# A change to a kernel

A Trainium2 kernel in raw Bass. Each change is traced through the code before it is run; then its result is given, and at the end why.

## The inputs

From the reference program:

~~~python
D_MODEL = 2048
BATCH = 1
SEQ = 256
DEPTH = 1
N_MIXERS = 2
N_META = 16
CONV_WIDTH = 31
HEAD_DIM = 64
N_HEADS = D_MODEL // HEAD_DIM
N_KV_HEADS = N_HEADS // 8
GROUP = N_HEADS // N_KV_HEADS
WINDOW = 128
BLOCK = 128
N_BUCKETS = 32
MAX_DISTANCE = 128
D_FF = ((8 * D_MODEL + 3 * 256 - 1) // (3 * 256)) * 256
QKV_WIDTH = (N_HEADS + 2 * N_KV_HEADS) * HEAD_DIM
RMS_EPS = 1e-6
LN_EPS = 1e-5
NEG_INF = -1e30
CHUNK = 64
FOX_HEADS = 8
FOX_HEAD_DIM = 128
FOX_WIDTH = FOX_HEADS * FOX_HEAD_DIM
Q_BLOCK = 128
FORGET_BIAS_INIT = 3.0
POOL_WINDOWS = (2, 4, 8, 16)
POOL_GROUPS = len(POOL_WINDOWS)
POOL_WIDTH = 1024
POOL_GROUP_DIM = POOL_WIDTH // POOL_GROUPS
N_BRANCHES = 2
IN_SPLITS = (
    FOX_WIDTH,
    2 * FOX_WIDTH,
    3 * FOX_WIDTH,
    3 * FOX_WIDTH + FOX_HEADS,
    3 * FOX_WIDTH + FOX_HEADS + POOL_WIDTH,
)
IN_COLS = 3 * FOX_WIDTH + FOX_HEADS + POOL_WIDTH + N_BRANCHES * D_MODEL
PEER_HEADS = 8
PEER_KEYS = 128
PEER_EXPERTS = PEER_KEYS * PEER_KEYS
def setup_inputs(seed=0):
    out = dict(first_inputs(seed))
    for name, value in second_inputs(seed + 1).items():
        if name != "x":
            out[name + "_2"] = value
    return out
def setup_inputs(seed=0):
    import zlib
    import numpy as np
    out = dict(_drawn_inputs(seed))
    spreads = {}
    factors = {'norm_ffn_post': 3.568,
     'norm1_g_2': 5.072,
     'q_norm_g_2': 8.0,
     'k_norm_g_2': 22.011,
     'pool_scale_2': 17.574,
     'norm2_g_2': 30.344}
    for name, (base, spread) in spreads.items():
        noise = np.random.default_rng([zlib.crc32(name.encode()), seed]).standard_normal(out[name].shape)
        drawn = base * np.exp(spread * noise) if base else spread * noise
        out[name] = jnp.asarray(drawn.astype(out[name].dtype))
    for name, factor in factors.items():
        out[name] = (out[name] * factor).astype(out[name].dtype)
    return out
~~~

## The kernel

This version passes the check below. Parts that the changes do not touch are left out, as marked.

~~~python
from contextlib import ExitStack, contextmanager
import numpy as np
import concourse.bass as bass
from concourse import mybir
D = 2048
T, META = 256, 16
TT = T // 128
KT = D // 128
L = META + T
FF = 5632
TAPS = 31
HEADS, HD = 8, 128
POOL_W = 1024
POOL_WINDOWS = (2, 4, 8, 16)
# ... lines 15 to 20 stand in the diff
PANELS = [("w_in", 32), ("w_out", 16), ("ffn", 132), ("qk", 16), ("pin", 8), ("v", 8),
          ("merge", 48), ("w_out_2", 16), ("query", 16)]
NPANELS = sum(n for _, n in PANELS)
COLUMNS = [("g_mix", KT), ("b_a", KT), ("b_g", KT), ("w_dw", KT * TAPS), ("b_dw", KT), ("ln_g", KT),
           ("ln_b", KT), ("g_ffn", KT), ("g_norm1", KT), ("g_q", 1), ("g_k", 1), ("pool_scale", 8)]
COL = {}
# ... lines 27 to 33 left out
    full, empty = signals.pop("full", {}), signals.pop("empty", {})
# ... lines 35 to 43 left out
PER_ROUND = {
# ... lines 45 to 65 left out
    "merged": per_round(merged_hi=4, act=4),
    "w_out_2": per_round(used=4, full={0: 1}, empty=each((0, 1))),
    "post_2": per_round(ssq=1, ms=1, root=1, rstd=1, xs=TT, evac=8, xn=TT, full=each(BANKS8), empty=each(BANKS8)),
    "query": per_round(used=4, full=each((0, 1, 2)), empty=each(range(4))),
# ... lines 70 to 75 stand in the diff
    def after(self, key, k):
        base = self.base.get(key, 0)
        assert isinstance(base, int) or self.low.get(key, 0) + k > 0, (key, k)
        return base + k
# ... lines 80 to 90 left out
        self.base = {**start, **{key: start.get(key, 0) + times * k for key, k in per.items()}}
        self.low = {**low, **{key: low.get(key, 0) + times * k for key, k in per.items()}}
    def past(self, stage, times=1):
        for key, k in PER_ROUND[stage].items():
            self.base[key] = self.base.get(key, 0) + times * k
            self.low[key] = self.low.get(key, 0) + times * k
# ... lines 97 to 103 stand in the diff
    K = 1024
    at = (nc.sbuf_base + 63) // 64 * 64
    names = set()
    def place(name, shape, offset, dt=f32):
        assert name not in names
        names.add(name)
        return nc.alloc_sbuf_tensor_at(name, shape, dt, offset=offset)
    def keep(name, shape, dt=f32):
        nonlocal at
# ... lines 113 to 124 stand in the diff
    fb = keep("s_forget_bias", [128, HEADS])
    stat = keep("s_stat", [128, 8])
    fg = keep("s_forget", [128, 6, TT * HEADS])
    cq = keep("s_cq", [128, TT * HEADS])
# ... lines 129 to 132 left out
    xres = keep("s_xres", [128, TT, D])
    ring0 = at
    raw = [keep(f"s_raw{i}", [128, 2048]) for i in range(4)]
    w_hi = [keep(f"s_w_hi{i}", [128, 2048], f32r) for i in range(2)]
    w_lo = [keep(f"s_w_lo{i}", [128, 2048], f32r) for i in range(2)]
    a_hi = keep("s_a_hi", [128, KT, L], f32r)
    a_lo = keep("s_a_lo", [128, KT, L], f32r)
    S = at
# ... lines 141 to 177 left out
    merged = place("s_merged", [128, KT, T], S + 0)
    gate1 = place("s_gate1", [128, 4, T], S + 33 * K)
    xn = place("s_xn", [128, TT, D], S + 0)
    g2_row = place("s_g2_row", [128, D], S + 33 * K)
# ... lines 182 to 226 stand in the diff
            return ctx.enter_context(nc.semaphore(name))
        raw_loaded = [sem(f"raw_loaded{i}") for i in range(4)]
        hi_ready = sem("hi_ready")
        split_ready = sem("split_ready")
        xs_late_ready = sem("xs_late_ready")
        panel_used = sem("panel_used")
        bank_full = [sem(f"bank_full{b}") for b in range(8)]
        bank_empty = [sem(f"bank_empty{b}") for b in range(8)]
        dve_passed = sem("dve_passed")
        dve_step = sem("dve_step")
        pool_step = sem("pool_step")
# ... lines 238 to 256 left out
        counts_ready = sem("counts_ready")
        z_step, z_ln, logf_ready = sem("z_step"), sem("z_ln"), sem("logf_ready")
        qsq_ready, qkn_ready = sem("qsq_ready"), sem("qkn_ready")
        lfb_ready = sem("lfb_ready")
# ... lines 261 to 267 stand in the diff
        v_loaded = [sem(f"v_loaded{i}") for i in range(NV)]
        dot_ready, gelu_ready, hid_ready = sem("dot_ready"), sem("gelu_ready"), sem("hid_ready")
        spread_ready, v_used = sem("spread_ready"), sem("v_used")
        acc_done, out_ready, stored = sem("acc_done"), sem("out_ready"), sem("stored")
# ... lines 272 to 275 left out
        def _(sp):
            sp.dma_start(meta_sb[:, :], meta).then_inc(meta_loaded, 16)
            for t in range(TT):
                sp.dma_start(xres[:, t, :], x[t * 128:(t + 1) * 128, :]).then_inc(x_loaded[t], 16)
            sp.dma_start(cols[:, :], columns).then_inc(cols_loaded, 16)
            for s in range(4):
                sp.dma_start(raw[s][:, :], stream[s]).then_inc(raw_loaded[s], 16)
            panels = stream.rearrange("(q s) p n -> q s p n", s=4)
            with sp.Fori(1, NPANELS // 4) as q:
                for s in range(4):
# ... lines 286 to 295 stand in the diff
            pool.memset(ident[:, :], 0.0).then_inc(pool_step, 1)
            pool.memset(ones[:, :], 1.0).then_inc(pool_step, 1)
# ... lines 298 to 304 stand in the diff
            pool.affine_select(out=tri_ones[:, :], in_=tri_ones[:, :], compare_op=ALU.is_ge, fill=0.0,
                               base=0, pattern=[[1, 256]], channel_multiplier=-1).then_inc(const_ready, 1)
            pool.affine_select(out=causal[:, :], in_=causal[:, :], compare_op=ALU.is_ge, fill=MASKED,
                               base=0, pattern=[[-1, 128]], channel_multiplier=1).then_inc(const_ready, 1)
            for row, src in ((bout_row, b_out), (gmix_row, g_mix_post), (gffn_row, g_ffn_post)):
                pool.dma_start(row[:, :], src.partition_broadcast(128)).then_inc(rows_loaded, 16)
            pool.dma_start(wf_raw[:, :, :], w_forget).then_inc(small_loaded, 16)
            pool.dma_start(fb[:, :], forget_bias.partition_broadcast(128)).then_inc(small_loaded, 16)
            pool.dma_start(group_sb[:, :, :, :], group_w).then_inc(small_loaded, 16)
            def step(ins):
                ins.then_inc(pool_step, 1)
                n.base["pool_step"] += 1
            def link(ins):
                step(ins)
                pool.wait_ge(pool_step, n.base["pool_step"])
# ... lines 320 to 324 left out
            for g, w in enumerate(POOL_WINDOWS):
                src, s = pin[:, 2 * g:2 * g + 2, :], 1
                own = src
                for k in range(g + 1):
# ... lines 329 to 331 left out
                    src, s = dst, 2 * s
                early = slice(PADP, PADP + w - 1)
                late = slice(PADP + w - 1, PADP + T)
                some = mixed[:, 2 * g:2 * g + 2, :]
                step(pool.tensor_scalar(some[:, :, w - 1:], src[:, :, late], 1.0 / w, None, ALU.mult))
                link(pool.tensor_tensor(some[:, :, 0:w - 1], src[:, :, early],
                                        inv_count[:, 0:w - 1].unsqueeze(1).to_broadcast([128, 2, w - 1]), ALU.mult))
                pool.tensor_tensor(some, some, own[:, :, PADP:], ALU.subtract).then_inc(mixed_ready, 1)
# ... lines 340 to 361 stand in the diff
                if k >= LAG:
                    gather_v(k - LAG)
        @block.scalar
        def _(act):
# ... lines 366 to 368 left out
            def split_hi(c):
                s = (c + 1) % 4
                act.wait_ge(raw_loaded[s], n.after("quad", (c + 1) // 4 + 1) * 16)
                act.wait_ge(panel_used, n.after("used", c))
                act.activation(w_hi[s % 2][:, :], raw[s][:, :], ACT.Copy).then_inc(hi_ready, 1)
# ... lines 374 to 395 left out
            with n.rounds(act, "norm0"):
# ... lines 397 to 399 left out
                act.activation(sq[0:META, 0:8, :].rearrange("p a t -> p (a t)"), meta_sb[:, :], ACT.Square,
                               accum_out=stat[0:META, 2:3])
# ... lines 402 to 407 left out
                act.activation(xs0[:, 0, :], xres[:, 0, :], ACT.Copy, scale=stat[:, 4:5]).then_inc(xs_ready, 1)
                act.activation(meta_sb[:, :], meta_sb[:, :], ACT.Copy, scale=stat[0:META, 6:7]).then_inc(xs_ready, 1)
# ... lines 410 to 417 left out
            with n.rounds(act, "w_in", 4) as i:
                for j in range(4):
                    wait(act, bank_empty[2 * j], n.after(f"empty{2 * j}", 0))
                    act.wait_ge(panel_used, n.after("used", 2 * j + 2))
                    act.activation(sig[:, j, :], bank[2 * j + 1][:, 0:L], ACT.Sigmoid,
                                   bias=cols[:, bass.ds(i * 4 + (COL["b_g"] + j), 1)]).then_inc(bank_empty[2 * j + 1], 1)
# ... lines 424 to 529 left out
            def exponentials():
                with n.rounds(act, "softmax"):
                    act.wait_ge(negmax_ready, n.after("negmax", 1))
                    for h in range(HEADS):
                        act.activation(lg0[:, h, :], lg0[:, h, :], ACT.Exp, bias=negmax[:, h:h + 1],
                                       accum_out=den[:, h:h + 1])
                        ins = act.activation(lg1[:, h, :], lg1[:, h, :], ACT.Exp, bias=negmax[:, HEADS + h:HEADS + h + 1],
                                             accum_out=den[:, HEADS + h:HEADS + h + 1])
# ... lines 538 to 570 left out
            with n.rounds(act, "gates_1"):
                for r in range(HEADS // 2):
                    with n.rounds(act, "heads"):
                        for e in range(2):
                            act.wait_ge(bank_full[e], n.after(f"full{e}", 1))
                            act.activation(pts[:, e, :], bank[e][:, 0:384], ACT.Copy).then_inc(bank_empty[e], 1)
                        split_hi(r)
                        for e in range(2):
                            act.wait_ge(bank_full[2 + e], n.after(f"full{2 + e}", 1))
                            act.activation(at_hi[:, 2 * r + e, :], bank[2 + e][:, 0:T], ACT.Copy).then_inc(evac_hi, 1)
# ... lines 581 to 596 left out
            with n.rounds(act, "merged"):
                act.wait_ge(part_ready, n.after("part", 0))
                for g in range(4):
                    act.activation(a_hi[:, 4 * g:4 * g + 4, 0:T], merged[:, 4 * g:4 * g + 4, :], ACT.Copy).then_inc(merged_hi, 1)
# ... lines 601 to 603 left out
            with n.rounds(act, "post_2"):
# ... lines 605 to 608 left out
                for t in range(TT):
                    act.activation(xs[:, t, :], xres[:, t, :], ACT.Copy, scale=stat[:, 4 + t:5 + t]).then_inc(xs_ready, 1)
# ... lines 611 to 631 left out
            with n.rounds(act, "keys"):
                for t in range(TT):
                    for b in range(4):
                        if t == b == 0:
                            continue
                        act.wait_ge(bank_full[4 * t + b], n.after(f"full{4 * t + b}", 1))
                        act.activation(score[:, t * PH + 2 * b:t * PH + 2 * b + 2, :].rearrange("p h k -> p (h k)"),
# ... lines 639 to 650 stand in the diff
                act.wait_ge(hid_ready, g + 1)
                wait(act, v_used, g + 1 - NW)
                for s in range(4):
                    for q in range(4):
                        own = slice(q * Q, (q + 1) * Q)
# ... lines 656 to 671 stand in the diff
            n = Counts()
            def col(name, k):
                return cols[:, COL[name] + k:COL[name] + k + 1]
            def step(ins):
                ins.then_inc(dve_step, 1)
                n.base["dve_step"] = n.base.get("dve_step", 0) + 1
            def settled(back=0):
                dve.wait_ge(dve_step, n.base["dve_step"] - back)
            def link(ins):
                step(ins)
                settled()
# ... lines 683 to 714 left out
            with n.rounds(dve, "norm0"):
# ... lines 716 to 718 left out
                dve.tensor_scalar(xs0[:, 1, :], xres[:, 1, :], stat[:, 5:6], None, ALU.mult).then_inc(xs_late_ready, 1)
                dve.wait_ge(cols_loaded, 16)
                for t, b in DVE_BANKS:
                    dve.wait_ge(bank_full[4 * t + b], n.after(f"full{4 * t + b}", 1))
                    gains = cols[:, COL["g_mix"] + 4 * b:COL["g_mix"] + 4 * b + 4].unsqueeze(2).to_broadcast([128, 4, 128])
                    dve.tensor_tensor(a_f[:, 4 * b:4 * b + 4, META + t * 128:META + (t + 1) * 128], four_tiles(4 * t + b), gains,
                                      ALU.mult).then_inc(bank_empty[4 * t + b], 1)
                dve.wait_ge(panel_used, n.after("used", 1))
                gains = cols[:, COL["g_mix"]:COL["g_mix"] + KT].unsqueeze(2).to_broadcast([128, KT, META])
                dve.tensor_tensor(a_f[:, :, 0:META], bank[0][:, 0:KT * META].rearrange("p (k m) -> p k m", k=KT), gains,
                                  ALU.mult).then_inc(bank_empty[0], 1)
                link(dve.memset(cvg[:, :, 0:TAPS - 1], 0.0))
            def glu(i, j):
                dve.wait_ge(panel_used, n.after("used", 2 * j + 2))
                dve.wait_ge(bank_empty[2 * j + 1], n.after(f"empty{2 * j + 1}", 1))
                dve.scalar_tensor_tensor(cvg[:, j, TAPS - 1:], bank[2 * j][:, 0:L],
                                         cols[:, bass.ds(i * 4 + (COL["b_a"] + j), 1)], sig[:, j, :],
                                         ALU.add, ALU.mult).then_inc(bank_empty[2 * j], 1)
# ... lines 737 to 929 left out
            def branches(i):
# ... lines 931 to 950 left out
                for j in range(4):
                    dve.wait_ge(bank_empty[4 + j], n.after(f"empty{4 + j}", 1))
                    dve.tensor_tensor(merged_tile(j), merged_tile(j), gate1[:, j, :], ALU.add).then_inc(part_ready, 1)
                dve.wait_ge(part_ready, n.after("part", 4))
            with n.rounds(dve, "gates_0"):
                with n.rounds(dve, "pool"):
                    split_lo(0)
                    split_lo(1)
                    with n.rounds(dve, "softmax"):
                        dve.wait_ge(exp_ready, n.after("exp", 1))
                        link(dve.reciprocal(den[:, :], den[:, :]))
                        dve.tensor_tensor(lg0[:, :, :], lg0[:, :, :], den[:, 0:HEADS].unsqueeze(2).to_broadcast([128, HEADS, 128]),
                                          ALU.mult).then_inc(prob_ready, 1)
                        dve.tensor_tensor(lg1[:, :, :], lg1[:, :, :], den[:, HEADS:].unsqueeze(2).to_broadcast([128, HEADS, 256]),
                                          ALU.mult).then_inc(prob_ready, 1)
# ... lines 966 to 986 left out
            with n.rounds(dve, "merged"):
                for g in range(4):
                    dve.wait_ge(merged_hi, n.after("merged_hi", g + 1))
                    dve.tensor_tensor(a_lo[:, 4 * g:4 * g + 4, 0:T], merged[:, 4 * g:4 * g + 4, :],
                                      a_hi[:, 4 * g:4 * g + 4, 0:T].bitcast(f32), ALU.subtract).then_inc(act_ready, 1)
            with n.rounds(dve, "w_out_2", 4) as i:
                for c in range(4):
                    split_lo(c)
                for t in range(TT):
                    if t == 0:
                        dve.wait_ge(bank_full[0], n.after("full0", 1))
                    else:
                        dve.wait_ge(panel_used, n.after("used", 4))
                    dst = xres[:, t, bass.ds(i * 512, 512)]
                    dve.tensor_tensor(dst, dst, bank[t][:, :], ALU.add).then_inc(bank_empty[t], 1)
            with n.rounds(dve, "post_2"):
# ... lines 1003 to 1005 left out
                for t in range(TT):
                    dve.wait_ge(xs_ready, n.after("xs", t + 1))
                    dve.tensor_tensor(xn[:, t, :], xs[:, t, :], g2_row[:, :], ALU.mult).then_inc(xn_ready, 1)
# ... lines 1009 to 1014 left out
            def sixteen(values, indices, src, rest):
                apart()
                link(dve.max(values[:, 0:8], src))
                apart()
                step(dve.max_index(indices[:, 0:8], values[:, 0:8], src))
                link(dve.match_replace(rest, values[:, 0:8], src, LOWEST))
                apart()
                link(dve.max(values[:, 8:16], rest))
# ... lines 1023 to 1034 stand in the diff
                link(dve.tensor_tensor(grid, val[:, 0:TOPK].unsqueeze(2).to_broadcast(square),
                                       val[:, TOPK:].unsqueeze(1).to_broadcast(square), ALU.add))
                sixteen(top[:, :], pos[:, :], cand[:, :], cand_rest[:, :])
                dve.tensor_scalar(gsum[:, 0:1], top[:, 0:1], -1.0, None, ALU.mult).then_inc(gate_max, 1)
            def pairs_experts(th):
                link(dve.tensor_scalar(pos1[:, :], pos[:, :], 4, None, ALU.logical_shift_right))
                step(dve.tensor_copy(posf[:, 0:TOPK], pos1[:, :]))
# ... lines 1042 to 1076 stand in the diff
                stored_0 = n.after("empty4", 1)
            with n.rounds(dve, "query"):
# ... lines 1079 to 1087 stand in the diff
                best_pairs()
                split_lo(1)
                split_lo(2)
# ... lines 1091 to 1117 stand in the diff
            def into(b, k):
                wait(pe, bank_empty[b], n.after(f"empty{b}", k))
            def panel(c):
# ... lines 1121 to 1126 left out
            def transposes(src, ready, key):
                for t in range(TT):
                    pe.wait_ge(ready, n.after(key, t + 1))
# ... lines 1130 to 1135 left out
            def feature_major(banks, tokens, c0, panels, kper, k, only=None, ready=None):
                width = len(banks) * 128
                for c in only or range(panels):
                    s = panel(c0 + c)
                    for j, b in enumerate(banks):
# ... lines 1141 to 1150 left out
                        if j == len(banks) - 1:
                            ins.then_inc(panel_used, 1)
                        elif c == panels - 1:
                            ins.then_inc(bank_full[b], 1)
            def token_major(banks, only=range(4), ready=None):
                for c in only:
# ... lines 1157 to 1159 left out
                    for t, b in enumerate(banks):
# ... lines 1161 to 1167 left out
                        if t == TT - 1:
                            ins.then_inc(panel_used, 1)
# ... lines 1170 to 1317 left out
            with n.rounds(pe, "gates_1"):
                for r in range(HEADS // 2):
                    with n.rounds(pe, "heads"):
                        for e in range(2):
# ... lines 1322 to 1325 left out
                            pe.transpose(bank[e][:, 256:384], lg1[:, h, 128:256], ident[:, :]).then_inc(bank_full[e], 1)
# ... lines 1327 to 1364 left out
                feature_major((0, 1, 2, 3), tokens, 0, 4, 4, 0)
            into(3, 0)
            with n.rounds(pe, "keys"):
                for t in range(TT):
# ... lines 1369 to 1380 stand in the diff
                    pe.wait_ge(v_loaded[k % NV], (k // NV + 1) * 16)
# ... lines 1382 to 1398 stand in the diff
        k, m = w.shape
        return w.reshape(k // 512, 4, 128, m // 512, 512).transpose(3, 0, 2, 1, 4).reshape(m // 512, k // 512, 128, 2048)
    def narrow(w):
        blocks = w.shape[1] // 256
        return w.reshape(2, 8, 128, blocks, 256).transpose(3, 0, 2, 1, 4).reshape(blocks, 2, 128, 2048)
    def column(v):
# ... lines 1405 to 1417 left out
    table = {"g_mix": column(a["norm_mix_pre"][0]), "b_a": column(b_in[:D]), "b_g": column(b_in[D:]),
             "w_dw": a["conv_w_dw"][0].reshape(TAPS, KT, 128).transpose(2, 1, 0).reshape(128, KT * TAPS),
             "b_dw": column(a["conv_b_dw"][0]), "ln_g": column(a["conv_ln_g"][0]), "ln_b": column(a["conv_ln_b"][0]),
             "g_ffn": column(a["norm_ffn_pre"][0]), "g_norm1": column(a["norm1_g_2"][0]),
             "g_q": column(a["q_norm_g_2"][0]), "g_k": column(a["k_norm_g_2"][0]), "pool_scale": column(a["pool_scale_2"][0])}
# ... lines 1423 to 1428 stand in the diff
        "w_forget": w_f.reshape(KT, 128, HEADS).transpose(1, 0, 2),
        "forget_bias": a["forget_bias_2"][0],
        "group_w": a["pool_group_w_2"][0].reshape(4, 2, 128, 256).transpose(2, 0, 1, 3),
# ... lines 1432 to 1448 left out
~~~

## The check

Each version is built for the chip and then run in the instruction-level simulator with its race detector on. The run must end, and the outputs must be finite and agree with the reference within bounds. A version can fail by a data race, a semaphore race, a deadlock, NaN or inf, wrong values, a read of memory that it has not written, or a refusal by the build. The simulator fills memory that was never written with NaN and refuses most reads of bytes that still belong to an earlier tile. The race detector takes semaphore waits and drains, with what follows from them, as order. Queue order serves between TensorE's matmuls and transposes, except in the row-tile case below; on another engine it does not order a compute instruction's write after an earlier compute instruction's read, whatever the distance. It also counts as data races, when nothing orders them, two engines on one PSUM bank and 32-partition quadrant, reads included; two matmuls from different row tiles of one tiling mode into one bank and quadrant; and two Pool instructions in which different Q7 cores both read or both write the same 16 partitions, the cores being counted from each operand's start partition. A wait on an engine's compute instruction covers its earlier compute instructions. Most reads of SBUF or PSUM bytes last written under another tensor's name are refused, padding included.

## Change 1, to the kernel above

~~~diff
--- before.py
+++ after.py
@@ -15,6 +15,7 @@
 PADP = 16
 PH, TOPK, NKEYS = 8, 16, 128
 SLOTS = PH * TOPK
+DENSE = 32
 RMS_EPS, LN_EPS = 1e-6, 1e-5
 LOWEST = -3.0e38
 MASKED = -1.0e30
@@ -70,6 +71,21 @@
     "keys_0": per_round(full={4: 1}, empty={4: 1}),
     "keys": per_round(full=each(range(1, 8)), empty=each(range(1, 8))),
 }
+def dense_block(d):
+    return (d + DENSE // 2) % DENSE
+def route_in(g):
+    return g - g // 5 + 1 if g % 5 < 4 and g - g // 5 + 1 < TT * PH else None
+def u_panels_in(i):
+    if 1 <= i <= 16:
+        return range(3 * (i - 1) // 2, 3 * i // 2)
+    return range(24 + 2 * (i - 18), 26 + 2 * (i - 18)) if 18 <= i < 22 else range(0)
+def token_fours_in(g, turn):
+    if 20 <= g < 22:
+        return range(4 * (g - 20) + turn, 4 * (g - 20) + turn + 1)
+    z = 4 * (g - 22) + turn
+    return range(8 + 56 * z // 36, 8 + 56 * (z + 1) // 36) if 22 <= g < 31 else range(0)
+def v_panels_in(i):
+    return range(5 * (i - 34) // 4, min(DENSE, 5 * (i - 33) // 4)) if i >= 34 and 5 * (i - 34) // 4 < DENSE else range(0)
 class Counts:
     def __init__(self):
         self.base, self.low = {}, {}
@@ -97,7 +113,7 @@
 def wait(engine, semaphore, value):
     if not (isinstance(value, int) and value <= 0):
         engine.wait_ge(semaphore, value)
-def two_layers(nc, stream, columns, x, meta, b_out, g_mix_post, g_ffn_post, g_norm2, w_forget,
+def two_layers(nc, stream, dense_u, columns, x, meta, b_out, g_mix_post, g_ffn_post, g_norm2, w_forget,
                forget_bias, group_w, keys, expert_u, expert_v, out):
     f32, f32r, u32 = mybir.dt.float32, mybir.dt.float32r, mybir.dt.uint32
     ACT, ALU, AX = mybir.ActivationFunctionType, mybir.AluOpType, mybir.AxisListType
@@ -113,12 +129,17 @@
         t = place(name, shape, at, dt)
         at += (int(np.prod(shape[1:])) * 4 + 63) // 64 * 64
         return t
+    before_cols = at
     cols = keep("s_cols", [128, NCOLS])
+    before_ident = at
     ident = keep("s_ident", [128, 128])
+    before_ones = at
     ones = keep("s_ones", [128, 128])
     tri_ones = keep("s_tri_ones", [128, 2 * 128])
     causal = keep("s_causal", [128, 128])
+    before_group = at
     group_sb = keep("s_group_w", [128, 4, 2, 256])
+    before_wf = at
     wf_raw = keep("s_wf_raw", [128, KT, HEADS])
     wf_hi = keep("s_wf_hi", [128, KT, HEADS], f32r)
     wf_lo = keep("s_wf_lo", [128, KT, HEADS], f32r)
@@ -182,45 +203,54 @@
     keys_sb = place("s_keys", [128, 2 * PH, NKEYS], S + 41 * K)
     qp = place("s_qp", [128, 2 * PH, T], S + 49 * K)
     score = place("s_score", [128, TT * PH, 2 * NKEYS], S + 16 * K)
-    NU, NV, NW, BATCH, LAG = 4, 8, 4, 4, 6
+    NU, NV, NW, BATCH, LAG = 4, 7, 4, 4, 6
     ROUTES, GROUPS = TT * PH, TOPK // BATCH
     Q = 32
-    u_slot = [place(f"s_u{i}", [128, D], ring0 + i * 8 * K) for i in range(NU)]
-    v_slot = [place(f"s_v{i}", [128, D], ring0 + (NU + i) * 8 * K) for i in range(NV)]
-    assert ring0 + (NU + NV) * 8 * K <= S
-    P0 = S + 66 * K
-    spread = [place(f"s_spread{i}", [128, 4, Q], P0 + i * 512) for i in range(NW)]
-    P0 += NW * 512
+    ha = place("s_ha", [128, DENSE, T], S + 16 * K)
+    u_slot = [place(f"s_u{i}", [128, D], ring0 + (2 + i) * 8 * K) for i in range(NU)]
+    free = [ring0 + 48 * K, ring0 + 56 * K, S + 48 * K, S + 56 * K, ring0 + 64 * K + (KT * L * 4), ring0 + 72 * K + (KT * L * 4),
+            ring0 - 16 * K]
+    v_slot = [place(f"s_v{i}", [128, D], free[i]) for i in range(NV)]
+    xnt = place("s_xnt", [128, KT, L], ring0 + 64 * K)
+    product_out = place("s_product_out", [128, D], before_group)
+    out_row = place("s_out_row", [128, TT, D], S + 16 * K)
+    spread = [place(f"s_spread{i}", [128, 4, Q], S + 64 * K + i * 512) for i in range(NW)]
+    room = [[S + 66 * K, 229368], [before_cols, before_ident], [before_ones, before_group], [before_wf, ring0 - 16 * K]]
     def small(name, n, dt=f32):
-        nonlocal P0
-        t = place(name, [128, n], P0, dt)
-        P0 += (4 * n + 63) // 64 * 64
-        return t
-    sc = small("s_sc", 2 * NKEYS)
+        size = (4 * n + 63) // 64 * 64
+        for piece in room:
+            if piece[0] + size <= piece[1]:
+                piece[0] += size
+                return place(name, [128, n], piece[0] - size, dt)
+        raise MemoryError(name)
+    one_key = small("s_one_key", 8 * NKEYS)
+    one_key_2 = small("s_one_key_2", 8 * DENSE)
+    slots_t = [small(f"s_slots_t{t}", 3 * SLOTS) for t in range(TT)]
+    picked = [small(f"s_picked{t}", 3 * SLOTS) for t in range(TT)]
+    cand = small("s_cand", TOPK * TOPK)
+    cand_rest = small("s_cand_rest", TOPK * TOPK)
+    pick = cand_rest
+    iota_i = small("s_iota_i", NKEYS, mybir.dt.int32)
+    iota_f = small("s_iota_f", NKEYS)
     sc_rest = small("s_sc_rest", NKEYS)
     val = small("s_val", 2 * TOPK)
     ind = small("s_ind", 2 * TOPK, u32)
     indf = small("s_indf", 2 * TOPK)
-    cand = small("s_cand", TOPK * TOPK)
-    cand_rest = small("s_cand_rest", TOPK * TOPK)
     top = small("s_top", TOPK)
     pos = small("s_pos", TOPK, u32)
     pos1 = small("s_pos1", TOPK, u32)
     posf = small("s_posf", 2 * TOPK)
-    pick = small("s_pick", TOPK * TOPK)
-    chosen = small("s_chosen", 2 * TOPK)
+    kept = small("s_kept", TOPK)
+    dense_f = small("s_dense_f", TOPK)
+    gate = small("s_pgate", TOPK)
+    gsum = small("s_gsum", 4)
     expert_f = [small(f"s_expert_f{i}", TOPK) for i in range(2)]
     u_index = [small(f"s_u_index{i}", TOPK, u32) for i in range(ROUTES)]
-    v_index = [place(f"s_v_index{i}", [128, 4, GROUPS], S + 33 * K + i * 64, u32) for i in range(ROUTES)]
-    gate = [small(f"s_pgate{i}", TOPK) for i in range(2)]
-    gsum = small("s_gsum", 4)
-    iota_i = small("s_iota_i", TOPK, mybir.dt.int32)
-    iota_f = small("s_iota_f", TOPK)
+    v_index = [small(f"s_v_index{i}", 4 * GROUPS, u32) for i in range(ROUTES)]
+    gate_kept = [small(f"s_gate_kept{i}", TOPK) for i in range(ROUTES)]
     adot = [small(f"s_adot{i}", TOPK) for i in range(2)]
     gelu = [small(f"s_gelu{i}", TOPK) for i in range(2)]
     hid = [small(f"s_hid{i}", TOPK) for i in range(2)]
-    assert P0 <= S + 78 * K, P0 - S
-    zeros = place("s_zeros", [128, 128], S + 65 * K)
     with ExitStack() as ctx:
         bank = [ctx.enter_context(nc.psum_tensor(f"bank{b}", [128, 512], f32)) for b in range(8)]
         def sem(name):
@@ -261,7 +291,10 @@
         negmax_ready, exp_ready, prob_ready = sem("negmax_ready"), sem("exp_ready"), sem("prob_ready")
         mixed_ready, part_ready = sem("mixed_ready"), sem("part_ready")
         merged_hi, xn_ready = sem("merged_hi"), sem("xn_ready")
-        zeros_ready, iota_ready = sem("zeros_ready"), sem("iota_ready")
+        iota_ready = sem("iota_ready")
+        xnt_ready, res_taken = sem("xnt_ready"), sem("res_taken")
+        gates_ready = sem("gates_ready")
+        one_key_ready, one_key_used = sem("one_key_ready"), sem("one_key_used")
         expert_ready, v_index_ready = sem("expert_ready"), sem("v_index_ready")
         gate_max, gate_exp = sem("gate_max"), sem("gate_exp")
         u_loaded = [sem(f"u_loaded{i}") for i in range(NU)]
@@ -286,10 +319,16 @@
                     sp.wait_ge(panel_used, q * 4 + (s - 4 + 1 + 1))
                     sp.dma_start(raw[s][:, :], panels[bass.ds(q, 1), s].rearrange("a p n -> (a p) n"))\
                         .then_inc(raw_loaded[s], 16)
+            for d in range(2 * DENSE):
+                sp.wait_ge(panel_used, NPANELS + 1 + d + 1 - (2 if d >= 2 else 4))
+                src = dense_u[d] if d < DENSE else expert_v[(d - DENSE) * NKEYS:(d - DENSE + 1) * NKEYS, :]
+                sp.dma_start(raw[d % 2][:, :], src).then_inc(raw_loaded[d % 2], 16)
             for t in range(TT):
-                sp.wait_ge(out_ready, t + 1)
-                sp.dma_start(out[t * 128:(t + 1) * 128, :], xres[:, t, :]).then_inc(stored, 16)
-            sp.wait_ge(stored, 16 * TT)
+                for c in range(4):
+                    sp.wait_ge(out_ready, 4 * t + c + 1)
+                    part = slice(c * 512, (c + 1) * 512)
+                    sp.dma_start(out[t * 128:(t + 1) * 128, part], out_row[:, t, part]).then_inc(stored, 16)
+            sp.wait_ge(stored, 16 * 4 * TT)
         @block.gpsimd
         def _(pool):
             n = Counts()
@@ -298,7 +337,8 @@
             pool.memset(tri_ones[:, :], 1.0).then_inc(pool_step, 1)
             pool.memset(causal[:, :], 0.0).then_inc(pool_step, 1)
             pool.iota(inv_count_i[:, :], pattern=[[1, 16]], base=1, channel_multiplier=0).then_inc(pool_step, 1)
-            n.base["pool_step"] = 5
+            pool.memset(a_lo[:, :, T:L].bitcast(f32), 0.0).then_inc(pool_step, 1)
+            n.base["pool_step"] = 6
             pool.wait_ge(pool_step, n.base["pool_step"])
             pool.affine_select(out=ident[:, :], in_=ident[:, :], compare_op=ALU.not_equal, fill=1.0,
                                base=0, pattern=[[-1, 128]], channel_multiplier=1).then_inc(const_ready, 1)
@@ -340,22 +380,26 @@
             pool.wait_ge(act_ready, 4 + 4)
             pool.dma_start(g2_row[:, :], g_norm2.partition_broadcast(128)).then_inc(late_loaded, 16)
             pool.dma_start(keys_sb[:, :, :], keys).then_inc(late_loaded, 16)
-            pool.iota(iota_i[:, :], pattern=[[1, TOPK]], base=0, channel_multiplier=0).then_inc(iota_ready, 1)
-            pool.memset(zeros[:, :], 0.0).then_inc(zeros_ready, 1)
+            pool.iota(iota_i[:, :], pattern=[[1, NKEYS]], base=0, channel_multiplier=0).then_inc(iota_ready, 1)
             pool.wait_ge(panel_used, NPANELS + 1)
             def gather_u(k):
                 th, slot = divmod(k, TOPK)
                 pool.wait_ge(expert_ready, th + 1)
                 wait(pool, dot_ready, k + 1 - NU)
                 index = bass.IndirectOffsetOnAxis(ap=u_index[th][:, slot:slot + 1], axis=0)
-                pool.indirect_dma_start(u_slot[k % NU][:, :], None, expert_u, index).then_inc(u_loaded[k % NU], 16)
+                pool.indirect_dma_start(u_slot[k % NU][:, :], None, expert_u, index, bounds_check=NKEYS * NKEYS - 1,
+                                        oob_is_err=False).then_inc(u_loaded[k % NU], 16)
             def gather_v(k):
                 th, slot = divmod(k, TOPK)
                 j, q = divmod(slot, 4)
                 pool.wait_ge(v_index_ready, th + 1)
+                if k == 0:
+                    pool.wait_ge(res_taken, 1)
+                    pool.wait_ge(xnt_ready, 1)
                 wait(pool, v_used, (k - NV) // 4 + 1)
-                index = bass.IndirectOffsetOnAxis(ap=v_index[th][:, q, j:j + 1], axis=0)
-                pool.indirect_dma_start(v_slot[k % NV][:, :], None, expert_v, index).then_inc(v_loaded[k % NV], 16)
+                index = bass.IndirectOffsetOnAxis(ap=v_index[th][:, q * GROUPS + j:q * GROUPS + j + 1], axis=0)
+                pool.indirect_dma_start(v_slot[k % NV][:, :], None, expert_v, index, bounds_check=NKEYS * NKEYS - 1,
+                                        oob_is_err=False).then_inc(v_loaded[k % NV], 16)
             for k in range(ROUTES * TOPK + LAG):
                 if k < ROUTES * TOPK:
                     gather_u(k)
@@ -639,12 +683,12 @@
                                        bank[4 * t + b][:, :], ACT.Copy).then_inc(bank_empty[4 * t + b], 1)
             def route(th):
                 act.wait_ge(gate_max, th + 1)
-                act.activation(gate[th % 2][:, :], top[:, :], ACT.Exp, bias=gsum[:, 0:1], accum_out=gsum[:, 1:2])\
+                act.activation(gate[:, :], top[:, :], ACT.Exp, bias=gsum[:, 0:1], accum_out=gsum[:, 1:2])\
                     .then_inc(gate_exp, 1)
                 act.wait_ge(expert_ready, th + 1)
                 for s in range(4):
                     for q in range(4):
-                        ins = act.activation(v_index[th][s * Q:(s + 1) * Q, q, :], expert_f[th % 2][q * Q:(q + 1) * Q, s::4], ACT.Copy)
+                        ins = act.activation(v_index[th][s * Q:(s + 1) * Q, q * GROUPS:(q + 1) * GROUPS], expert_f[th % 2][q * Q:(q + 1) * Q, s::4], ACT.Copy)
                 ins.then_inc(v_index_ready, 1)
             def spreads(g):
                 th, j = divmod(g, GROUPS)
@@ -656,16 +700,31 @@
                         ins = act.activation(spread[g % NW][s * Q:(s + 1) * Q, q, :], ident[own, own], ACT.Copy,
                                              scale=hid[th % 2][own, 4 * j + s:4 * j + s + 1])
                 ins.then_inc(spread_ready, 1)
+            def dense_hidden(d):
+                b = 4 + d % 2
+                act.wait_ge(panel_used, NPANELS + 1 + d + 1)
+                if d in (DENSE // 2, 3 * DENSE // 4):
+                    act.wait_ge(expert_ready, PH if d == DENSE // 2 else ROUTES)
+                act.activation(ha[:, dense_block(d), :], bank[b][:, 0:T], ACT.Gelu_apprx_tanh).then_inc(bank_empty[b], 1)
+            def slots_transposed(t):
+                act.wait_ge(bank_full[6 + t], slots_full[t])
+                act.activation(slots_t[t][:, :], bank[6 + t][:, 0:3 * SLOTS], ACT.Copy).then_inc(bank_empty[6 + t], 1)
+            slots_full = [n.after(f"full{6 + t}", 1) for t in range(TT)]
             route(0)
             for g in range(ROUTES * GROUPS):
                 th, j = divmod(g, GROUPS)
-                if j == 2 and th + 1 < ROUTES:
-                    route(th + 1)
+                if g == 20:
+                    for t in range(TT):
+                        slots_transposed(t)
                 if g:
                     spreads(g - 1)
+                    for d in u_panels_in(g - 1):
+                        dense_hidden(d)
                 part = slice(j * BATCH, (j + 1) * BATCH)
                 act.wait_ge(dot_ready, (g + 1) * BATCH)
                 act.activation(gelu[th % 2][:, part], adot[th % 2][:, part], ACT.Gelu_apprx_tanh).then_inc(gelu_ready, 1)
+                if route_in(g):
+                    route(route_in(g))
             spreads(ROUTES * GROUPS - 1)
         @block.vector
         def _(dve):
@@ -1023,12 +1082,10 @@
                 apart()
                 link(dve.max_index(indices[:, 8:16], values[:, 8:16], rest))
             square = [128, TOPK, TOPK]
-            def best_keys(th, halves):
-                if 0 in halves:
-                    link(dve.tensor_copy(sc[:, :], score[:, th, :]))
-                for half in halves:
-                    sixteen(val[:, half * TOPK:(half + 1) * TOPK], ind[:, half * TOPK:(half + 1) * TOPK],
-                            sc[:, half * NKEYS:(half + 1) * NKEYS], sc_rest[:, :])
+            def best_keys(th, half):
+                keys_of = slice(half * NKEYS, (half + 1) * NKEYS)
+                part = slice(half * TOPK, (half + 1) * TOPK)
+                sixteen(val[:, part], ind[:, part], score[:, th, keys_of], sc_rest[:, :])
             def best_pairs():
                 step(dve.tensor_copy(indf[:, :], ind[:, :]))
                 grid = cand[:, :].rearrange("p (a b) -> p a b", a=TOPK)
@@ -1042,35 +1099,64 @@
                 link(dve.tensor_scalar(pos[:, :], pos[:, :], TOPK - 1, None, ALU.bitwise_and))
                 link(dve.tensor_copy(posf[:, TOPK:], pos[:, :]))
                 picks = pick[:, :].rearrange("p (k a) -> p k a", a=TOPK)
+                key = [picked[th // PH][:, half * SLOTS + th % PH * TOPK:][:, 0:TOPK] for half in range(2)]
                 for half in range(2):
                     part = slice(half * TOPK, (half + 1) * TOPK)
-                    link(dve.tensor_tensor(picks, iota_f[:, :].unsqueeze(1).to_broadcast(square),
+                    link(dve.tensor_tensor(picks, iota_f[:, 0:TOPK].unsqueeze(1).to_broadcast(square),
                                            posf[:, part].unsqueeze(2).to_broadcast(square), ALU.is_equal))
                     link(dve.tensor_tensor(picks, picks, indf[:, part].unsqueeze(1).to_broadcast(square), ALU.mult))
-                    link(dve.tensor_reduce(chosen[:, part], picks, AX.X, ALU.add))
+                    link(dve.tensor_reduce(key[half], picks, AX.X, ALU.add))
                 wait(dve, v_index_ready, th - 1)
-                link(dve.scalar_tensor_tensor(expert_f[th % 2][:, :], chosen[:, 0:TOPK], float(NKEYS), chosen[:, TOPK:], ALU.mult, ALU.add))
+                step(dve.tensor_scalar(kept[:, :], key[0], float(DENSE), None, ALU.is_ge))
+                step(dve.tensor_scalar(dense_f[:, :], key[0], float(DENSE), float(2 * NKEYS * NKEYS), ALU.is_lt, ALU.mult))
+                link(dve.scalar_tensor_tensor(expert_f[th % 2][:, :], key[0], float(NKEYS), key[1], ALU.mult, ALU.add))
+                link(dve.tensor_tensor(expert_f[th % 2][:, :], expert_f[th % 2][:, :], dense_f[:, :], ALU.add))
                 dve.tensor_copy(u_index[th][:, :], expert_f[th % 2][:, :]).then_inc(expert_ready, 1)
             def gates_softmax(th):
+                mine = picked[th // PH][:, 2 * SLOTS + th % PH * TOPK:][:, 0:TOPK]
                 dve.wait_ge(gate_exp, th + 1)
                 link(dve.reciprocal(gsum[:, 2:3], gsum[:, 1:2]))
-                link(dve.tensor_scalar(gate[th % 2][:, :], gate[th % 2][:, :], gsum[:, 2:3], None, ALU.mult))
-            def route(th):
-                best_keys(th, (0, 1))
-                best_pairs()
-                pairs_experts(th)
-                gates_softmax(th)
+                link(dve.tensor_scalar(mine, gate[:, :], gsum[:, 2:3], None, ALU.mult))
+                dve.tensor_tensor(gate_kept[th][:, :], mine, kept[:, :], ALU.mult).then_inc(gates_ready, 1)
+            def route(th, turn):
+                if turn < 2:
+                    best_keys(th, turn)
+                elif turn == 2:
+                    best_pairs()
+                else:
+                    pairs_experts(th)
             def dot(k):
                 th, slot = divmod(k, TOPK)
                 dve.wait_ge(u_loaded[k % NU], (k // NU + 1) * 16)
-                dve.tensor_tensor_reduce(out=u_slot[k % NU][:, :], in0=u_slot[k % NU][:, :], in1=xn[:, th // PH, :],
+                wait(dve, dot_ready, k)
+                dve.tensor_tensor_reduce(out=product_out[:, :], in0=u_slot[k % NU][:, :], in1=xn[:, th // PH, :],
                                          scale=1.0, scalar=0.0, op0=ALU.mult, op1=ALU.add,
                                          accum_out=adot[th % 2][:, slot:slot + 1]).then_inc(dot_ready, 1)
+            def one_keys(f):
+                if f in (0, 32):
+                    t = f // 32
+                    dve.wait_ge(bank_empty[6 + t], n.after(f"empty{6 + t}", 1))
+                wait(dve, one_key_used, f - 1)
+                for token in range(4 * f, 4 * f + 4):
+                    column = slots_t[token // 128][:, token % 128:]
+                    own, own_2 = slice(token % 8 * NKEYS, (token % 8 + 1) * NKEYS), slice(token % 8 * DENSE, (token % 8 + 1) * DENSE)
+                    dve.tensor_scalar(one_key[:, own], iota_f[:, :], column[:, SLOTS:SLOTS + 1], None, ALU.is_equal)
+                    ins = dve.tensor_scalar(one_key_2[:, own_2], iota_f[:, 0:DENSE], column[:, 0:1], column[:, 2 * SLOTS:2 * SLOTS + 1],
+                                            ALU.is_equal, ALU.mult)
+                ins.then_inc(one_key_ready, 1)
+            def gated(group):
+                b = 6 + group % 2
+                if group == 0:
+                    for a in range(2):
+                        dve.wait_ge(bank_empty[4 + a], n.after(f"empty{4 + a}", DENSE // 2))
+                dve.wait_ge(one_key_used, 4 * (group + 1))
+                some = ha[:, :, 16 * group:16 * (group + 1)]
+                dve.tensor_tensor(some, some, bank[b][:, :].rearrange("p (t g) -> p g t", t=16), ALU.mult).then_inc(bank_empty[b], 1)
             def hidden(g):
                 th, j = divmod(g, GROUPS)
                 part = slice(j * BATCH, (j + 1) * BATCH)
                 dve.wait_ge(gelu_ready, g + 1)
-                dve.tensor_tensor(hid[th % 2][:, part], gelu[th % 2][:, part], gate[th % 2][:, part], ALU.mult).then_inc(hid_ready, 1)
+                dve.tensor_tensor(hid[th % 2][:, part], gelu[th % 2][:, part], gate_kept[th][:, part], ALU.mult).then_inc(hid_ready, 1)
             dve.wait_ge(iota_ready, 1)
             link(dve.tensor_copy(iota_f[:, :], iota_i[:, :]))
             with n.rounds(dve, "keys_0"):
@@ -1079,9 +1165,9 @@
                 split_lo(0)
                 split_lo(1)
                 dve.wait_ge(bank_empty[4], stored_0)
-                best_keys(0, (0,))
+                best_keys(0, 0)
                 split_lo(2)
-                best_keys(0, (1,))
+                best_keys(0, 1)
                 split_lo(3)
             with n.rounds(dve, "query"):
                 split_lo(0)
@@ -1091,27 +1177,37 @@
             with n.rounds(dve, "keys"):
                 stored_all = n.after("empty7", 1)
             pairs_experts(0)
+            dve.wait_ge(panel_used, NPANELS + 1)
+            for half in range(2):
+                some = slice(half * 8, (half + 1) * 8)
+                ins = dve.tensor_tensor(xnt[:, some, 0:T], a_hi[:, some, 0:T].bitcast(f32), a_lo[:, some, 0:T].bitcast(f32), ALU.add)
+            ins.then_inc(xnt_ready, 1)
             gates_softmax(0)
             dve.wait_ge(bank_empty[7], stored_all)
-            def result(t):
-                dve.wait_ge(acc_done, t + 1)
-                for c in range(4):
-                    part = slice(c * 512, (c + 1) * 512)
-                    ins = dve.tensor_tensor(xres[:, t, part], xres[:, t, part], bank[4 * t + c][:, :], ALU.add)
-                ins.then_inc(out_ready, 1)
+            def result(t, c):
+                dve.wait_ge(acc_done, 4 * t + c + 1)
+                dve.tensor_copy(out_row[:, t, c * 512:(c + 1) * 512], bank[4 * t + c][:, :]).then_inc(out_ready, 1)
             for g in range(ROUTES * GROUPS):
-                th, j = divmod(g, GROUPS)
-                if j == 2 and th + 1 < ROUTES:
-                    route(th + 1)
-                dot(g * BATCH)
-                if g:
-                    hidden(g - 1)
-                for k in range(g * BATCH + 1, (g + 1) * BATCH):
-                    dot(k)
-                if th == PH + 1 and j == 0:
-                    result(0)
+                for turn in range(BATCH):
+                    dot(g * BATCH + turn)
+                    if turn == 0 and g:
+                        hidden(g - 1)
+                        if route_in(g - 1):
+                            gates_softmax(route_in(g - 1))
+                    if route_in(g):
+                        route(route_in(g), turn)
+                    for f in token_fours_in(g, turn):
+                        if f >= 8 and f % 4 == 0:
+                            gated(f // 4 - 2)
+                        one_keys(f)
+                if g in (31, 32):
+                    gated(g - 31 + 14)
+                if g == 61:
+                    for c in range(4):
+                        result(0, c)
             hidden(ROUTES * GROUPS - 1)
-            result(1)
+            for c in range(4):
+                result(1, c)
         @block.tensor
         def _(pe):
             n = Counts()
@@ -1369,12 +1465,46 @@
                     for two in range(4):
                         if t or two:
                             key_scores(t, two, 4 * t + two)
-            def nothing(t, start):
+            def residual(t):
                 for c in range(4):
-                    ins = pe.matmul(bank[4 * t + c][:, :], zeros[:, :], xn[:, 0, 0:512], start=start, stop=not start)
+                    ins = pe.matmul(bank[4 * t + c][:, :], ident[:, :], xres[:, t, c * 512:(c + 1) * 512], start=True, stop=False)
                 return ins
+            def dense_u_panel(d):
+                b = 4 + d % 2
+                if d == 0:
+                    pe.wait_ge(xnt_ready, 1)
+                into(b, d // 2)
+                pe.wait_ge(raw_loaded[d % 2], (NPANELS // 4 + d // 2 + 1) * 16)
+                for k in range(KT):
+                    ins = pe.matmul(bank[b][:, 0:T], raw[d % 2][:, k * 128:(k + 1) * 128], xnt[:, k, 0:T], start=k == 0, stop=k == KT - 1)
+                ins.then_inc(panel_used, 1)
+            def dense_v_panel(d):
+                pe.wait_ge(raw_loaded[d % 2], (NPANELS // 4 + (DENSE + d) // 2 + 1) * 16)
+                for t in range(TT):
+                    for c in range(4):
+                        ins = pe.matmul(bank[4 * t + c][:, :], ha[:, d, t * 128:(t + 1) * 128], raw[d % 2][:, c * 512:(c + 1) * 512],
+                                        start=False, stop=d == DENSE - 1 and t == 0)
+                        if d == DENSE - 1 and t == 0:
+                            ins.then_inc(acc_done, 1)
+                ins.then_inc(panel_used, 1)
+            def slots_transposed(t):
+                pe.wait_ge(gates_ready, PH * (t + 1))
+                into(6 + t, 0)
+                for kind in range(3):
+                    ins = pe.transpose(bank[6 + t][:, kind * SLOTS:(kind + 1) * SLOTS], picked[t][:, kind * SLOTS:(kind + 1) * SLOTS], ident[:, :])
+                ins.then_inc(bank_full[6 + t], 1)
+            def token_four(f):
+                b = 6 + f // 4 % 2
+                if f % 4 == 0:
+                    into(b, 1 + f // 8)
+                pe.wait_ge(one_key_ready, f + 1)
+                for token in range(4 * f, 4 * f + 4):
+                    own, own_2 = slice(token % 8 * NKEYS, (token % 8 + 1) * NKEYS), slice(token % 8 * DENSE, (token % 8 + 1) * DENSE)
+                    ins = pe.matmul(bank[b][:, token % 16 * DENSE:(token % 16 + 1) * DENSE], one_key[:, own], one_key_2[:, own_2],
+                                    start=True, stop=True)
+                ins.then_inc(one_key_used, 1)
             def adds(g):
-                t = g // (PH * GROUPS)
+                t, last = g // (PH * GROUPS), g == ROUTES * GROUPS - 1
                 pe.wait_ge(spread_ready, g + 1)
                 for q in range(4):
                     k = 4 * g + q
@@ -1382,17 +1512,34 @@
                 for c in range(4):
                     for q in range(4):
                         ins = pe.matmul(bank[4 * t + c][q * Q:(q + 1) * Q, :], spread[g % NW][:, q, :],
-                                        v_slot[(4 * g + q) % NV][:, c * 512:(c + 1) * 512], start=False, stop=False)
-                ins.then_inc(v_used, 1)
-            pe.wait_ge(zeros_ready, 1)
+                                        v_slot[(4 * g + q) % NV][:, c * 512:(c + 1) * 512], start=False, stop=last)
+                    if last:
+                        ins.then_inc(acc_done, 1)
+                if not last:
+                    ins.then_inc(v_used, 1)
             for b in range(8):
                 into(b, 0)
-            for t in range(TT):
-                nothing(t, True)
-                for g in range(t * PH * GROUPS, (t + 1) * PH * GROUPS):
-                    adds(g)
-                nothing(t, False).then_inc(acc_done, 1)
-INPUTS = ("stream", "columns", "x", "meta", "b_out", "g_mix_post", "g_ffn_post", "g_norm2", "w_forget",
+            residual(0).then_inc(res_taken, 1)
+            for i in range(ROUTES * GROUPS + 2):
+                for d in u_panels_in(i):
+                    dense_u_panel(d)
+                if i == 19:
+                    for t in range(TT):
+                        slots_transposed(t)
+                if i == 34:
+                    for b in (4, 5):
+                        into(b, DENSE // 2)
+                    for b in (6, 7):
+                        into(b, 1 + 8)
+                    residual(1)
+                for d in v_panels_in(i):
+                    dense_v_panel(d)
+                if i >= 2:
+                    adds(i - 2)
+                for turn in range(BATCH):
+                    for f in token_fours_in(i, turn):
+                        token_four(f)
+INPUTS = ("stream", "dense_u", "columns", "x", "meta", "b_out", "g_mix_post", "g_ffn_post", "g_norm2", "w_forget",
           "forget_bias", "group_w", "keys", "expert_u", "expert_v")
 def laid_out(a):
     def wide(w):
@@ -1423,6 +1570,8 @@
     keys = np.stack([a["peer_sub_keys_1_2"][0], a["peer_sub_keys_2_2"][0]], 1)
     return {
         "stream": np.concatenate([first] + flat, 0),
+        "dense_u": np.stack([a["peer_expert_u_2"][0][g * NKEYS:(g + 1) * NKEYS].reshape(NKEYS, KT, 128).transpose(2, 1, 0).reshape(128, -1)
+                             for g in map(dense_block, range(DENSE))], 0),
         "columns": np.concatenate([table[name] for name, _ in COLUMNS], 1),
         "x": a["x"][0], "meta": a["meta_tokens"], "b_out": a["conv_b_out"][0],
         "g_mix_post": a["norm_mix_post"][0], "g_ffn_post": a["norm_ffn_post"][0], "g_norm2": a["norm2_g_2"][0],
~~~

### Trace

**Step 1, the diff in order.**
- Helpers: `DENSE = 32`, plus the schedules `dense_block`, `route_in`, `u_panels_in`, `token_fours_in` and `v_panels_in`.
- SBUF: `ha`, `xnt`, `out_row` and `product_out` are new. `u_slot` and `v_slot` move, `NV` becomes 7, and `small` allocates from a list of pieces.
- Semaphores: `xnt_ready`, `res_taken`, `gates_ready`, `one_key_ready` and `one_key_used` arrive; `zeros_ready` goes.
- SP: 64 more loads into `raw[0..1]`; the output leaves in eight parts from `out_row`.
- Pool: memset of `a_lo[:, :, T:L]`; both gathers gain `bounds_check=NKEYS * NKEYS - 1, oob_is_err=False`.
- ACT: single `gate`, `dense_hidden`, `slots_transposed`, new place for `route`.
- DVE: routing spread over turns, `kept`, `dense_f`, `gate_kept`, `one_keys`, `gated`, `xnt`, new `result`.
- PE: residual by identity, dense U and V panels, slot transposes, `token_four`, new `acc_done`.
- Host: `dense_u` is packed in `dense_block` order.

**Step 2, `ha` over `score`.** `score` lies at S+16K to S+32K, and `ha` at S+16K to S+48K. Does a dense panel overwrite scores still needed? Panels d=0..15 go to blocks 16..31, from S+32K. d=16 goes to block 0 and waits `expert_ready` 8, so routes 0..7 have finished reading. d=24 goes to block 8 and waits 16. `route_in(17)` is 17-3+1 = 15, so route 15 ends in group 17. d=24 is in `u_panels_in(18)`, run by ACT at g=19. It is ordered, with no cycle.

**Step 3, raw panels.** SP waits `NPANELS + d` for d ≥ 2, which is panel d-2 used (`NPANELS + 1 + (d-2) + 1`). The load targets and counts are `raw[d % 2]` and `(NPANELS // 4 + d // 2 + 1) * 16`; for d=32 in the V half the index is `(DENSE + 0) // 2 = 16`, which is consistent. The slots match.

**Step 4, routing buffers.** `gate`, `gsum`, `kept` and `top` are now single. Could the next route overwrite them? Route 1 runs in group 0 and its `gates_softmax(1)` in group 1 turn 0; `best_pairs` for route 2 is group 1 turn 2. `gates_softmax` waits `gate_exp`, after which ACT has read `top`. ACT writes `gate` again only after the later `gate_max`, which covers DVE's earlier reads. For `kept`, the linked instructions between its read and the next write supply the waits. `expert_f` keeps `wait(dve, v_index_ready, th - 1)`.

**Step 5, dense gates.** DVE's `one_keys(f)` waits `one_key_used` at f-1, so the half used by f-2 is free. The first use of `slots_t` waits `bank_empty[6 + t]`. Does PE reach `slots_transposed` at i=19? It needs 16 `gates_ready`, the last in DVE group 18 turn 0. Group 18 needs U gathers freed by DVE's earlier dots, and the V gathers ahead of them on Pool need earlier adds, so it proceeds. `gated(0)` occurs at f=8 (g=22, z=0). It waits for 4 uses and all 32 dense hidden blocks; ACT finishes those at g=22 after `spreads(21)`, whose `hidden(21)` DVE issues before `gated`. No circle appears.

**Step 6, accumulators.** Banks 4..7 serve as scratch until i=34, where PE waits 16 empties on 4 and 5 and nine on 6 and 7, then starts `residual(1)`. The adds of t=1 begin at g=32, which is i=34, after that. The last V panel, d=31, is in `v_panels_in(59)`. `acc_done` reaches 4 there, and `result(0, c)` at g=61 waits 1..4. The last adds bring 5..8 for `result(1, c)`. `out_row` covers blocks 0..15 of `ha`, whose V reads precede.

**Step 7, other overlays.** `xnt` sits on `a_hi`, element for element. DVE waits `panel_used` of `NPANELS + 1` first, and only columns 0:T are written and read. `v_slot[6]` sits on `xres[:, 0]`; gather 0 waits `res_taken`, while `residual(1)` reads the other 8 KiB. `product_out` takes 8192 bytes, exactly the size of `group_sb`. `dot` waits `dot_ready` at k, so its overwrites are ordered. The `small` pieces depend on addresses left out, so that total cannot be formed.

**Step 8, skipped gather rows.** `dense_f` is 2·128·128 = 32768 where key 1 is below 32. The index then exceeds 16383, so with `oob_is_err=False` that row is skipped and its partition of the slot gets no data. Who wrote those bytes before the first read? `u_slot[0]` is at ring0+16K: `raw` fills ring0 to +32K and `w_hi` +32K to +48K, so the four U slots lie on `raw[2]`, `raw[3]`, `w_hi[0]` and `w_hi[1]`. No printed line writes `u_slot` except `indirect_dma_start`; no memset of it exists.

`dot(0)` then reads all 128 partitions: `in0=u_slot[k % NU][:, :]`. Any token of the first 128 whose slot-0 first key is below 32 leaves its row last written as `raw2`. With 32 of 128 keys dense, such tokens are to be expected among 128. `dve.wait_ge(u_loaded[...])` gives order, not contents.

**Step 9, does the mask close it?** `gate_kept` multiplies the hidden value by 0, so stale finite rows would not change the result. The `a_lo` memset fits the same idea: it makes the bytes under `v_slot[4]` and `v_slot[5]` finite. That protects values, but the check refuses the read itself when bytes were last written under another name, and a zero factor comes after the read. `v_slot` has the same defect: slots 0 and 1 on `w_lo`, 2 and 3 on `keys_sb` and `qp`, 4 and 5 on `a_lo`, 6 on `xres`. PE's `adds` reads whole 128-row slots.

**Step 10, weighing.** Semaphore counts and schedules close where printed. The remaining fault is the read of skipped slot rows, first met by `dot(0)` or one of the next three, on every schedule with dense picks. The doubt is whether the simulator counts a skipped row as written by the gather; the Trainium skill does not say. The forecast is a refused read of stale bytes.

Verdict before the run: it reads memory that it has not written, or goes out of bounds (chance of passing: 32 in 100).

### Result

The version passed the check. It also gave the right result on a Trainium2 chip.

## Why change 1 passed

A near version failed with a data race:

~~~text
RaceCondition: Single-core race (core 0)
READ(s_slots_t0_142) without proper synchronization with prior op WRITE(s_slots_t0_142) which is Activation instruction #1264, but this READ is only synchronized with Activation instructions through #1263.
Prior Instruction I-4773 : ACT Activation wait:S[bank_full6]>=44 out=[dt.float32@s_slots_t0_142_set:[[384, 128], [1, 384]]] in=[dt.float32@bank6_set:[[512, 128], [1, 384]], 0, 1, 0] func=ActivationFunctionType.Copy  update:S[bank_empty6]++1
[cut]
~~~

From that version to this one:

~~~diff
--- before.py
+++ after.py
@@ -1134,4 +1134,7 @@
                                          accum_out=adot[th % 2][:, slot:slot + 1]).then_inc(dot_ready, 1)
             def one_keys(f):
+                if f in (0, 32):
+                    t = f // 32
+                    dve.wait_ge(bank_empty[6 + t], n.after(f"empty{6 + t}", 1))
                 wait(dve, one_key_used, f - 1)
                 for token in range(4 * f, 4 * f + 4):
~~~

The place where the near version broke is the hand-over of `slots_t`. PE transposes the slots into `bank[6 + t]`. ACT copies them out with `act.activation(slots_t[t][:, :], ...)`, which increments `bank_empty[6 + t]`. DVE then reads `slots_t` in `one_keys` as scalar columns. The other wait there, `wait(dve, one_key_used, f - 1)`, is no wait at f = 0, so there it says nothing about ACT's copy.

`dve.wait_ge(bank_empty[6 + t], n.after(f"empty{6 + t}", 1))` at f = 0 and f = 32 closes it for both token tiles, and later calls follow on the same engine.

The near version lacks exactly those three lines. Its message names the ACT write of `s_slots_t0_142`, instruction #1264, waiting on `bank_full6` and updating `bank_empty6`, and says the read was synchronized only through #1263, one short. The reading instruction is cut from the text; the only reads of `slots_t` in the code are the two `tensor_scalar` lines of `one_keys`.

The rule comes from the code and the message: a cross-engine read needs a wait that covers that write. The Trainium skill agrees that engines run in parallel and order only through semaphores.

The trace in hindsight. Step 8 and the middle of step 9 went wrong. From "no memset of it exists" the trace inferred that `dot(0)` meets rows "last written as `raw2`", and step 9 held that "the check refuses the read itself". It assumed that a gather with `oob_is_err=False` leaves skipped rows under the old name. The pass shows no such refusal; how the simulator marks those rows is not shown.

The printed code did show deliberate care for stale contents: `gate_kept` zeroes the dense picks, and the `a_lo` memset over `T:L` makes bytes under `v_slot[4]` and `v_slot[5]` finite. Step 9 saw this and still ranked the refusal first. Step 10 carried that false fault into the forecast, though it admitted that the bookkeeping was unknown.

The second part of that finding, the same defect in `v_slot`, falls likewise. The schedule counts in steps 2, 3, 5 and 6 hold on recount, and step 5 did name the deciding `bank_empty[6 + t]` wait.

To carry over. When one engine evacuates a PSUM bank into SBUF for another, check that the reader's first use follows a wait that covers that evacuation. For gathers that skip rows, check that stale bytes are finite and masked; this pass shows that the skip alone is no ground for forecasting a refused read.
